# A change to a kernel

A Trainium2 kernel in raw Bass. Each change is traced through the code before it is run; then its result is given, and at the end why.

## The inputs

From the reference program:

~~~python
D_MODEL = 1024
BATCH = 1
SEQ = 256
DEPTH = 2
SSD_EXPAND = 2
SSD_INNER = SSD_EXPAND * D_MODEL
SSD_HEAD_DIM = 64
SSD_HEADS = SSD_INNER // SSD_HEAD_DIM
SSD_GROUPS = 4
SSD_STATE = 128
SSD_CONV = 5
SSD_CHUNK = 128
SSD_CONV_CH = SSD_INNER + 2 * SSD_GROUPS * SSD_STATE
DIFF_HEAD_DIM = 64
DIFF_HEADS = D_MODEL // (2 * DIFF_HEAD_DIM)
DIFF_WIDTH = DIFF_HEADS * 2 * DIFF_HEAD_DIM
Q_BLOCK = 128
ROPE_THETA = 10000.0
MEM_TOKENS = 256
CROSS_HEADS = 4
CROSS_HEAD_DIM = D_MODEL // CROSS_HEADS
CROSS_WIDTH = CROSS_HEADS * CROSS_HEAD_DIM
N_BRANCH = 3
IN_COLS = (SSD_INNER + SSD_CONV_CH + 2 * SSD_HEADS + 4 * DIFF_WIDTH
           + 2 * CROSS_WIDTH + N_BRANCH * D_MODEL)
DEEPNORM_ALPHA = (2 * DEPTH) ** 0.25
DEEPNORM_BETA = (8 * DEPTH) ** -0.25
NORM_EPS = 1e-5
N_META = 16
CONV_GROUPS = 8
CONV_GROUP_DIM = 64
D_CONV = CONV_GROUPS * CONV_GROUP_DIM
CONV_WIDTH = 3
MLA_HEADS = 8
QK_NOPE = 64
QK_ROPE = 32
V_HEAD = 64
Q_LORA = 256
KV_LORA = 128
NEG_INF = -1e30
def setup_inputs(seed=0):
    out = dict(first_inputs(seed))
    for name, value in second_inputs(seed + 1).items():
        if name != "x":
            out[name + "_2"] = value
    return out
def setup_inputs(seed=0):
    import zlib
    import numpy as np
    out = dict(_drawn_inputs(seed))
    spreads = {}
    factors = {'mem': 6.403,
     'conv_b': 8.0,
     'd_skip': 8.0,
     'ssd_norm_w': 8.0,
     'diff_lam': 8.0,
     'diff_norm_w': 8.0,
     'w_mem_kv': 6.037,
     'w_br_cross': 6.103,
     'gate_b': 8.0,
     'ln_g': 3.697,
     'ln_b': 3.611,
     'mix_b_gate_2': 8.0,
     'q_norm_g_2': 8.0,
     'kv_norm_g_2': 8.0}
    for name, (base, spread) in spreads.items():
        noise = np.random.default_rng([zlib.crc32(name.encode()), seed]).standard_normal(out[name].shape)
        drawn = base * np.exp(spread * noise) if base else spread * noise
        out[name] = __import__('jax').numpy.asarray(drawn.astype(out[name].dtype))
    for name, factor in factors.items():
        out[name] = (out[name] * factor).astype(out[name].dtype)
    return out
~~~

## The kernel

This version passes the check below. Parts that the changes do not touch are left out, as marked.

~~~python
import math
from contextlib import ExitStack
import concourse.bass as bass
from concourse import mybir
import numpy as np
F32 = mybir.dt.float32
F32R = mybir.dt.float32r
I32 = mybir.dt.int32
ACT = mybir.ActivationFunctionType
ALU = mybir.AluOpType
AXX = mybir.AxisListType.X
ds = bass.ds
# ... lines 13 to 15 left out
DEPTH = 2
# ... lines 17 to 20 left out
SSD_INNER, SSD_HEADS, GROUPS, HEADS_PER_GROUP = 2048, 32, 4, 8
# ... lines 22 to 25 left out
DQ0 = DT0 + 2 * SSD_HEADS
# ... lines 27 to 132 left out
def build(nc, a):
    ctx = ExitStack()
    with ctx:
# ... lines 136 to 154 left out
        cum_rows = nc.alloc_sbuf_tensor_at("cum_rows", [P, 2 * SEQ], F32R, offset=big_at + 4 * 7168)
# ... lines 156 to 159 left out
        w_dt = sb("w_dt", [P, DEPTH, KT, 2 * SSD_HEADS])
        w_dt_hi = sb("w_dt_hi", [P, DEPTH, KT, 2 * SSD_HEADS], F32R)
        w_dt_lo = sb("w_dt_lo", [P, DEPTH, KT, 2 * SSD_HEADS], F32R)
        dt_bias = sb("dt_bias_b", [P, DEPTH, 64])
        neg_a = sb("neg_a", [P, DEPTH, 64])
        skip_all = sb("skip_all", [P, DEPTH, SSD_HEADS])
# ... lines 166 to 170 left out
        a_tok = sb("a_tok", [P, 2, 64])
        cum_tok = sb("cum_tok", [P, 2, 64])
        head_sel = sb("head_sel", [P, SSD_HEADS], F32R)
# ... lines 174 to 178 left out
        ps = [ctx.enter_context(nc.psum_tensor(f"ps{i}", [P, 512], F32)) for i in range(8)]
# ... lines 180 to 239 left out
        dt_x = view(big, 4096, 8, 128)
# ... lines 241 to 264 left out
        q_rot, q_head = cut(2, TOK2), cut(2, TOK2)
        v2_tok = cut(3, 2 * VH)
        s_m, s_m2 = cut(2, 3 * P), cut(2, TOK2)
        p_h, p_h2, pT = view(scratch, 0, 2, 3 * P), view(scratch, 4 * TOK2, 2, TOK2), view(scratch, 8 * TOK2, 2, 432)
        out_tok = view(big, 0, 2, D)
        ident_in = sem("ident_in")
        x_in = [sem(f"x_half_in{h}") for h in range(2)]
        mem_in = [sem(f"mem_half_in{h}") for h in range(2)]
        pos_in = sem("positions_in")
        tabs_in = sem("tabs_in")
        rows_in = sem("conv_rows_in")
        late_rows_in = sem("late_rows_in")
        w_dt_in = sem("w_dt_in")
        wr = [sem(f"weights_in{i}") for i in range(RAW + 1)]
        hi_ready = sem("weights_hi_ready")
        lo_ready = sem("weights_lo_ready")
        gd = sem("tile_done")
# ... lines 282 to 288 stand in the diff
                 "o_var o_rsq att_ready dg_tanh cg_tanh cs_done cs_max cp_ready cn_ready "
                 "cturned cT_ready cpv_done cross_ready "
                 "y_hi_ready y_split branch_part merged_sum merged_hi merged_ready mean_done centred x_summed off_summed sq_summed sq_ready off_done off_squared var_done var_ready rstd_ready ln_scaled bias_ready x_full "
                 "ff_tanh h_hi_ready h_ready down_part mla_weights conv2_made mla_hi lat_squared lsum_done lvar_ready lrs_ready lat_ready "
                 "krot_done kr_ready q_ready s2_done s2_masked s2_max "
                 "lam_dot lam_exp nega_exp angles_ready p2_ready p2_norm p2_turned p2T_ready pv2_done mla_ready x_out out_turned out_copied_act out_copied_dve")
        S = {n: sem(n) for n in names.split()}
        block = ctx.enter_context(nc.Block())
        def rows(w):
            return w.rearrange("l (k p) c -> l p k c", p=P)
        W = {n: rows(a[n]) for n in ("w_in", "w_mem_kv", "w_br_ssd", "w_br_diff", "w_br_cross", "w_out",
                                     "ffn1_w_up_2", "ffn1_w_down_2", "ffn2_w_up_2", "ffn2_w_down_2", "mix_w_in_2", "w_uq_2",
                                     "w_ukv_2", "w_br_conv_2", "w_br_mla_2", "w_o_2")}
        def wcols(name, l, k0, nk, c, n):
            return W[name][ds(l, 1), :, k0:k0 + nk, ds(c, n)].rearrange("l p k c -> p (l k) c")
        @block.sync
        def _(sp):
            def const_cols(c, n, s):
                sp.dma_start(const[:, c:c + n], a["constants"][:, c:c + n]).then_inc(s, 16)
            def load(s, dst, src):
                sp.dma_start(dst, src).then_inc(s, 16)
            def spread(src):
                return src.unsqueeze(0).to_broadcast([P, src.shape[0]])
# ... lines 312 to 314 left out
            for src, dst, s in ((a["mem"][0], mem_tok, mem_in), (a["x"][0], x_tok, x_in)):
                for h in range(2):
                    c = slice(h * (D // 2), (h + 1) * (D // 2))
                    sp.dma_start(dst[:, :, c], src.rearrange("(t p) d -> p t d", p=P)[:, :, c]).then_inc(s[h], 16)
            def early_params():
                load(rows_in, rows_a[0:PA_ROWS, :, :], a["conv_w"].rearrange("l k (t p) -> (k t) l p", p=P))
                for at, src in ((PB_CONVB, a["conv_b"]), (PB_NORM, a["ssd_norm_w"]), (PB_LNG, a["ln_g"]),
                                (PB_LNB, a["ln_b"]), (PB_DNW, a["diff_norm_w"])):
                    n = src.shape[1] // P
                    load(rows_in, rows_b[at:at + n, :, :], src.rearrange("l (t p) -> t l p", p=P))
                load(rows_in, rows_b[PB_GATE:PB_GATE + 24, :, :], a["gate_b"].rearrange("l b (t p) -> (b t) l p", p=P))
            def late_params():
                const_cols(P, K_INV - P, tabs_in)
                const_cols(K_SUB, P, tabs_in)
                for l in range(DEPTH):
                    load(w_dt_in, w_dt[:, l, :, :], a["w_in"][l].rearrange("(k p) c -> p k c", p=P)[:, :, DT0:DT0 + 64])
                    if l == 0:
                        for dst, src in ((neg_a, a["a_log"]), (dt_bias, a["dt_bias"])):
                            load(params_in, dst.rearrange("p l n -> p (l n)"), spread(src.rearrange("l d h -> (l d h)")))
                        load(params_in, skip_all.rearrange("p l n -> p (l n)"), spread(a["d_skip"].rearrange("l h -> (l h)")))
                        load(params_in, lam_in.rearrange("p l n -> p (l n)"), spread(a["diff_lam"].rearrange("l a b -> (l a b)")))
                for at, src in ((PC_LNG, a["ln_g_2"]), (PC_LNB, a["ln_b_2"]), (PC_GATE, a["mix_b_gate_2"]),
                                (PC_CONV, a["conv_w_2"])):
                    n = src.shape[1] * src.shape[2] // P
                    load(late_rows_in, rows_c[at:at + n, :, :], src.rearrange("l b (t p) -> (b t) l p", p=P))
                for at, src in ((PC_QN, a["q_norm_g_2"]), (PC_KVN, a["kv_norm_g_2"])):
                    n = src.shape[1] // P
                    load(late_rows_in, rows_c[at:at + n, :, :], src.rearrange("l (t p) -> t l p", p=P))
                load(late_rows_in, meta_tok[0:META, 0, :], a["meta_tokens_2"])
            def unit(Q, u, l, *pieces):
# ... lines 345 to 350 left out
                for dst, src in moves:
                    sp.dma_start(dst, src).then_inc(wr[slot], 16)
# ... lines 353 to 357 left out
            for l in range(DEPTH):
                L = l * L1_Q
                for g in range(GROUPS):
# ... lines 361 to 367 left out
                    if g == 0:
                        if l == 0:
                            sp.wait_ge(S["mem_ready"], 4)
# ... lines 371 to 382 left out
                with sp.Fori(0, 4) as i:
# ... lines 384 to 390 left out
            def feed_forward(l, Q, up, down):
                with sp.Fori(0, FT // 2) as i:
                    for u in range(2):
                        cols(Q + i, u, l, up, u * D_FF + i * 256)
                with sp.Fori(0, 2) as i:
                    for u in range(6):
                        cols(Q + i * 3 + DN_Q, u, l, down, (u // 3) * 256 + i * 512, (u % 3) * 8, DOWN_KT[u % 3])
            with sp.Fori(0, DEPTH) as l:
# ... lines 399 to 404 left out
                with sp.Fori(0, 4) as i:
# ... lines 406 to 414 left out
                with sp.Fori(0, 2) as i:
# ... lines 416 to 428 left out
            sp.dma_start(a["out"][0, P:2 * P, 512:D], out_tok[:, 1, 512:D]).then_inc(out_done, 16)
            sp.wait_ge(out_done, 64)
        @block.gpsimd
        def _(pool):
            def add_bias(NL, n):
                pool.wait_ge(S["bias_ready"], NL + 1)
                pool.wait_ge(S["x_ready"], NL * KT + KT + KT)
                for o in range(KT):
                    x = xT[:, o, TOK2 - n:TOK2]
                    m = pool.tensor_tensor(x, x, norm_bias[:, o:o + 1].to_broadcast([P, n]), ALU.add)
                m.then_inc(S["x_full"], 1)
            pool.memset(idle, 0.0).then_inc(S["idle_ready"], 1)
            pool.wait_ge(params_in, 16 * 4)
            for l in range(DEPTH):
                for h in range(2):
                    pool.drain()
                    pool.tensor_copy(skip[h * 64:(h + 1) * 64, l, :],
                                     skip_all[h * 64:(h + 1) * 64, l, :].rearrange("p (t h) -> p h t", h=2)[:, h, :])
            pool.drain()
            pool.sem_inc(S["skip_ready"], 1)
            with pool.Fori(0, DEPTH) as l:
                pool.drain()
# ... lines 451 to 456 stand in the diff
                        pool.wait_ge(S["y_squared"], l * 16 + p * 2 + t + 1)
                        pool.tensor_tensor(y_sum[:, :], y_sum[:, :], y_sq[:, t, :], ALU.add).then_inc(S["sq_added"], 1)
                add_bias(l, SEQ)
            with pool.Fori(0, 3 * DEPTH - 2) as n:
                add_bias(n + DEPTH, TOK2)
            add_bias(4 * DEPTH - 2, SEQ)
        @block.tensor
        def _(pe):
            mm = pe.matmul
            def bank(T, k):
                pe.wait_ge(gf[k % 2], T + k // 2 + 1)
            def tile(T, k, out, pairs):
                bank(T, k)
                n = len(pairs)
                for j, (w, x) in enumerate(pairs):
                    m = mm(out, w, x, start=(j == 0), stop=(j == n - 1))
# ... lines 473 to 494 left out
            def first_three(Q, T, x, ready, n):
# ... lines 496 to 500 left out
                for j in range(KT):
                    pe.wait_ge(S["x_hi_ready"], ready + j + 1)
# ... lines 503 to 506 left out
                    pe.wait_ge(S["x_ready"], ready + j + 1)
# ... lines 508 to 551 left out
            pe.wait_ge(S["idle_ready"], 1)
            idle_products(ps[7], WARM_MEM)
            pe.wait_ge(ident_in, 16)
            turn_tokens(mem_tok, mem_banks, mem_in, "mem_turned")
            idle_products(ps[7], WARM_X)
            turn_tokens(x_tok, x_banks, x_in, "x_turned")
            pe.wait_ge(S["mem_ready"], 1)
            idle_products(ps[5], WARM_W)
            pe.wait_ge(S["mem_ready"], 4)
            def turn_rows():
# ... lines 562 to 567 left out
                m.then_inc(S["rows_turned"], 1)
            def turn_late():
# ... lines 570 to 575 left out
                m.then_inc(S["late_turned"], 1)
            def first_tile():
                bank(0, 0)
                split(0, 0)
                for j in range(KT):
                    pe.wait_ge(S["x_hi_ready"], j + 1)
                    mm(ps[0][:, 0:SEQ], w_hi[:, 0, j, :], x1[0][:, j, :], start=(j == 0), stop=False)
                    mm(ps[0][:, 0:SEQ], w_lo[:, 0, j, :], x1[0][:, j, :], start=False, stop=False)
                    pe.wait_ge(S["x_ready"], j + 1)
# ... lines 585 to 589 left out
                pe.wait_ge(S["xT_ready"], 2)
                pe.wait_ge(tabs_in, 32)
            tri_le, tri_ge = mu[:, 0:P], ml[:, P:2 * P]
            for l in range(DEPTH):
                L, LH = l * L1_Q, l * L1_H + SETUP_H
                def dt_tiles():
                    pe.wait_ge(S["dt_lo_ready"], l + 1)
                    for t in range(2):
                        out = ps[2 + t][:, 0:64]
                        for j in range(KT):
                            xh, xl = [x[:, j, META + t * P:META + (t + 1) * P] for x in (x_hi, x_lo)]
                            wh, wl = [w[:, ds(l, 1), j, :].rearrange("p a c -> p (a c)") for w in (w_dt_hi, w_dt_lo)]
                            mm(out, xh, wh, start=(j == 0), stop=False)
                            mm(out, xh, wl, start=False, stop=False)
                            m = mm(out, xl, wh, start=False, stop=(j == KT - 1))
                        m.then_inc(S["dt_done"], 1)
                def cumulate():
                    pe.wait_ge(S["a_ready"], l + 1)
                    for d, t, parts in ((0, 0, ((tri_le, 0),)), (0, 1, ((ones, 0), (tri_le, 1))),
                                        (1, 1, ((tri_ge, 1),)), (1, 0, ((ones, 1), (tri_ge, 0)))):
                        c = slice(d * SSD_HEADS, (d + 1) * SSD_HEADS)
                        for j, (w, src) in enumerate(parts):
                            mm(ps[4][:, t * 64 + d * SSD_HEADS:t * 64 + (d + 1) * SSD_HEADS], w, a_tok[:, src, c],
                               start=(j == 0), stop=(j == len(parts) - 1))
                    fwd, bwd = slice(0, SSD_HEADS), slice(SSD_HEADS, 2 * SSD_HEADS)
                    rows_out = ps[7][0:SSD_HEADS, :]
                    mm(rows_out[:, 0:SEQ], a_tok[:, 0, fwd], mu, start=True, stop=False)
                    mm(rows_out[:, P:SEQ], a_tok[:, 1, fwd], tri_le, start=False, stop=True)
                    mm(rows_out[:, SEQ:2 * SEQ], a_tok[:, 1, bwd], ml, start=True, stop=False)
                    mm(rows_out[:, SEQ:SEQ + P], a_tok[:, 0, bwd], tri_ge, start=False, stop=True).then_inc(S["row_done"], 1)
                for g in range(GROUPS):
                    Q, T, G = L + g * 4 + A_Q, LH + g * 8 + A_H, l * GROUPS + g
                    if g == 0:
                        if l == 0:
                            first_tile()
                        else:
                            first_three(Q, T, x1, l * KT, SEQ)
                        dt_tiles()
                    for k in range(3 if g == 0 else 0, 9):
                        if l == g == 0 and k == 3:
                            pe.wait_ge(S["rows_free"], 1)
                        proj(Q, T, k, k, x1, own=ps[5] if g == 0 and k == 3 else None)
                        if l == g == 0 and k == 5:
                            pe.wait_ge(S["xT_ready"], 4)
# ... lines 634 to 645 stand in the diff
                            m = pe.transpose(ps[4 + 3 * t][:, j * P:(j + 1) * P], xbc[:, j, t * P:(t + 1) * P], ident)
                        m.then_inc(S["xs_turned"], 1)
                    pe.wait_ge(S["conv_ready"], G * 6 + 6)
# ... lines 649 to 654 stand in the diff
                        h = g * HEADS_PER_GROUP + j
                        sel = head_sel[:, h:h + 1].to_broadcast([P, P])
                        mm(ps[2 + j % 2][:, :], sel, cum_rows[:, :], start=True, stop=True).then_inc(S["bc_done"], 1)
                    def head_pair(p):
                        if p >= 2:
                            pe.wait_ge(S["y_gated"], G * 4 + p - 1)
                        if p == 0:
                            pe.wait_ge(S["xdt_ready"], G + 1)
                        pe.wait_ge(S["w_ready"], G * 8 + 2 * p + 2)
                        b = ps[4 + 2 * (p % 2)]
                        for n, (d, t, w, q) in enumerate(((0, 0, slice(0, 256), slice(0, SEQ)), (0, 1, slice(256, 384), slice(P, SEQ)),
                                                          (1, 0, slice(384, 512), slice(0, P)), (1, 1, slice(512, 768), slice(0, SEQ)))):
                            for e in range(2):
                                j = 2 * p + e
                                m = mm(b[e * 64:(e + 1) * 64, q], x_dt[:, 2 * d + t, j * 64:(j + 1) * 64], decay[:, j % 4, w],
                                       start=(n == 0), stop=(n == 3), skip_group_check=True)
                                if n == 3:
# ... lines 672 to 767 left out
                with pe.Fori(0, 4) as i:
# ... lines 769 to 810 left out
            def feed_forward(f, Q, T, NL, x, size):
                first_three(Q, T, x, NL * KT, size)
                proj(Q, T, 3, 3, x, size, own=ps[5])
                with pe.Fori(0, FT // 2 - 1) as i:
# ... lines 815 to 834 left out
            for l in range(DEPTH):
# ... lines 836 to 851 left out
                with pe.Fori(0, 4) as i:
# ... lines 853 to 921 left out
        def _(act):
            def fn(out, in_, f, **kw):
                return act.activation(out, in_, f, **kw)
            def copy(out, in_, scale=1.0):
                return act.activation(out, in_, ACT.Copy, scale=scale)
# ... lines 927 to 929 left out
            def split(Q, p):
# ... lines 931 to 936 left out
                copy(w_hi[:, p % PARTS, :, :], raw_at(slot)[:, :, (p % 2) * P:(p % 2 + 1) * P]).then_inc(hi_ready, 1)
# ... lines 938 to 942 left out
            def first_squares(NL, b_col, params, n):
                copy(norm_bias[:, :], params[:, ds(b_col, KT)]).then_inc(S["bias_ready"], 1)
# ... lines 945 to 952 left out
            def layer_norm(NL, eps, n, last_split, final=False):
# ... lines 954 to 961 left out
                for o in range(KT):
                    act.wait_ge(S["ln_scaled"], NL * KT + o + 1)
                    fn(x_hi[:, o, c], xT[:, o, c], ACT.Identity, bias=norm_bias[:, o:o + 1]).then_inc(S["x_hi_ready"], 1)
# ... lines 965 to 967 left out
            for b in range(4):
                act.wait_ge(S["mem_turned"], b + 1)
                copy(mem_hi[:, 2 * b:2 * b + 2, :], pair(mem_banks[b])).then_inc(S["mem_hi_ready"], 1)
            act.wait_ge(S["angles_ready"], 1)
            fn(sinT[:, :], red[:, 0, :], ACT.Sin)
            fn(cosT[:, :], red[:, 1, :], ACT.Sin).then_inc(S["rope_ready"], 1)
            def x_first(b):
                act.wait_ge(S["x_turned"], b + 1)
                copy(x_hi[:, 2 * b:2 * b + 2, META:TOK2], pair(x_banks[b])).then_inc(S["x_hi_ready"], 2)
# ... lines 977 to 980 left out
            act.wait_ge(S["rows_turned"], 1)
            at = 0
            for dst, pieces in ((pa_all, ((0, PA_ROWS, 0.5),)),
                                (pb_all, ((PB_CONVB, PB_NORM, 0.5), (PB_NORM, PB_GATE, 1.0), (PB_GATE, PB_LNG, 0.5), (PB_LNG, PB_ROWS, 1.0)))):
                n = dst.shape[2]
                for lo, hi, s in pieces:
                    m = copy(dst[:, :, lo:hi], ps[5][:, at:at + DEPTH * n].rearrange("p (l n) -> p l n", l=DEPTH)[:, :, lo:hi], s)
                at += DEPTH * n
            m.then_inc(S["rows_free"], 1)
            act.wait_ge(tabs_in, 32)
            def dt_weights(l):
                act.wait_ge(w_dt_in, 16 * DEPTH)
                copy(w_dt_hi[:, l, :, :], w_dt[:, l, :, :]).then_inc(S["dt_hi_ready"], 1)
            def small_params():
                act.wait_ge(params_in, 16 * 4)
                fn(neg_a[:, :, :], neg_a[:, :, :], ACT.Exp).then_inc(S["nega_exp"], 1)
                copy(head_sel[2 * SSD_HEADS:P, :], const[2 * SSD_HEADS:P, K_ID:K_ID + SSD_HEADS])
                for r in (0, SSD_HEADS):
                    m = copy(head_sel[r:r + SSD_HEADS, :], const[r:r + SSD_HEADS, K_ID + r:K_ID + r + SSD_HEADS])
                m.then_inc(S["sel_ready"], 1)
                act.wait_ge(S["lam_dot"], 1)
                fn(stats[:, 4:8], stats[:, 0:4], ACT.Exp).then_inc(S["lam_exp"], 1)
            def x_copy(b):
                act.wait_ge(S["x_ready"], KT)
                copy(xT[:, 2 * b:2 * b + 2, META:TOK2], pair(x_banks[b])).then_inc(S["xT_ready"], 1)
            def late_copies():
                act.wait_ge(S["late_turned"], 1)
                for lo, hi, s in ((0, PC_GATE, 1.0), (PC_GATE, PC_CONV, 0.5), (PC_CONV, PC_ROWS, 1.0)):
                    copy(pc_all[:, :, lo:hi], ps[4][:, 0:DEPTH * PC_ROWS].rearrange("p (l n) -> p l n", l=DEPTH)[:, :, lo:hi], s)
                meta = ps[4][:, SEQ:SEQ + KT * META].rearrange("p (f s) -> p f s", f=KT)
                copy(xT[:, :, 0:META], meta)
                copy(x_hi[:, :, 0:META], meta).then_inc(S["late_free"], 1)
# ... lines 1013 to 1015 left out
            for l in range(DEPTH):
                L, LH = l * L1_Q, l * L1_H + SETUP_H
                turned_layers = l + 1
                for g in range(GROUPS):
                    Q, T, G = L + g * 4 + A_Q, LH + g * 8 + A_H, l * GROUPS + g
                    def conv_tanh(j):
                        act.wait_ge(S["conv_acc"], G * 6 + j + 1)
# ... lines 1023 to 1026 left out
                    copy(conv_in[:, :, 0:2], zeros)
                    copy(conv_in[:, :, 2 + SEQ:4 + SEQ], zeros)
                    for j in range(6):
                        done(T, j)
                        bank = {2: ps[6], 3: ps[5]}.get(j, ps[j % 2]) if g == 0 else ps[j % 2]
                        copy(conv_in[:, j, 2:2 + SEQ], bank[:, 0:SEQ]).then_inc(gf[j % 2], 1)
                        act.drain()
                        first = g * 4 + j if j < 4 else g + 16 + 4 * (j - 4)
                        fn(xbc[:, j, :], conv_in[:, j, 0:SEQ], ACT.Identity, scale=taps[:, ds(l * PA_ROWS + first, 1)],
                           bias=pb_[:, ds(l * PB_ROWS + first + PB_CONVB, 1)]).then_inc(S["first_tap"], 1)
# ... lines 1037 to 1042 left out
                            if j in (2, 3):
                                x_copy(j)
                            if j == 5:
                                late_copies()
                        if g == 0 and j == 2:
                            act.wait_ge(S["dt_pre"], l + 1)
                            fn(dt_x[:, 2, :], dt_x[:, 1, :], ACT.Exp).then_inc(S["dt_exp"], 1)
                    def z_tile(j):
                        done(T, 6 + j)
                        copy(z_silu[:, j, :], ps[j % 2][:, 0:SEQ])
                        if j >= 2:
                            act.wait_ge(S["conv_ready"], G * 6 + j + 3)
                        fn((z_t if j < 2 else xbc_t)[:, j % 2, :], ps[j % 2][:, 0:SEQ], ACT.Tanh, scale=0.5).then_inc(gf[j % 2], 1)
                        split(Q, 6 + j + 4)
                    z_tile(0)
                    conv_tanh(5)
                    z_tile(1)
                    z_tile(2)
                    if g == 0:
                        act.wait_ge(S["row_done"], l + 1)
                        copy(cum_rows[0:SSD_HEADS, :], ps[7][0:SSD_HEADS, :]).then_inc(S["row_hi"], 1)
                        copy(cum_tok[:, :, :].rearrange("p t h -> p (t h)"), ps[4][:, 0:2 * 64]).then_inc(S["cum_ready"], 1)
                        act.drain()
                    cuts = ((0, 0, slice(0, 256), slice(0, 256)), (0, 1, slice(256, 384), slice(128, 256)),
                            (1, 0, slice(384, 512), slice(256, 384)), (1, 1, slice(512, 768), slice(256, 512)))
                    def decays(j):
                        act.wait_ge(S["bc_done"], G * 8 + j + 1)
                        for d, t, to, of in cuts:
                            at = d * SSD_HEADS + g * HEADS_PER_GROUP + j
                            m = fn(expo[:, j % 2, to], ps[2 + j % 2][:, of], ACT.Relu, scale=-1.0, bias=cum_tok[:, t, at:at + 1])
                        m.then_inc(S["expo_ready"], 1)
                        act.drain()
                        if j >= 4:
                            act.wait_ge(S["y_done"], G * 8 + j - 3)
                        fn(decay[:, j % 4, :], expo[:, j % 2, :], ACT.Exp, scale=-1.0).then_inc(S["decay_ready"], 1)
                    def gate(j):
                        done(T, 10 + j)
                        fn(gate1[:, ds(g * 6 + j, 1), :].rearrange("p a s -> p (a s)"), ps[j % 2][:, 0:SEQ], ACT.Tanh, scale=0.5,
                           bias=pb_[:, ds(l * PB_ROWS + g * 6 + (PB_GATE + j), 1)]).then_inc(gf[j % 2], 1)
                        split(Q, 10 + j + 4)
                    def square_y(p):
                        act.wait_ge(S["y_gated"], G * 4 + p + 1)
# ... lines 1085 to 1099 left out
                def y_first(c):
                    copy(y_hi[:, 4 * c:4 * c + 4, :], y_all[:, 4 * c:4 * c + 4, :]).then_inc(S["y_hi_ready"], 1)
                for i in range(4):
                    Q, T, N = L + i * 4 + B_Q, LH + i * 8 + B_H, l * 4 + i
                    def evac(k, out, scale=1.0):
                        done(T, k)
                        copy(out, ps[k % 2][:, 0:SEQ], scale).then_inc(gf[k % 2], 1)
# ... lines 1107 to 1129 left out
                    if i == 0:
                        act.wait_ge(S["ssq_done"], l + 1)
                        copy(rs_ssd[:, 0, :], ps[7][:, 0:SEQ]).then_inc(S["ssd_sum"], 1)
# ... lines 1133 to 1143 left out
                    for h in range(2):
                        act.wait_ge(S["mix_turned"], N * 2 + h + 1)
                        copy(p_mixT[h].rearrange("p a b -> p (a b)"), ps[6 + h][:, :]).then_inc(S["mixT_ready"], 1)
# ... lines 1147 to 1161 left out
                    copy(pcT.rearrange("p a b -> p (a b)"), ps[5][:, :]).then_inc(S["cT_ready"], 1)
# ... lines 1163 to 1176 left out
                for i in range(4):
# ... lines 1178 to 1189 left out
                    copy(x_hi[:, ds(i * 2, 2), META:TOK2], m_sum).then_inc(S["merged_hi"], 1)
# ... lines 1191 to 1200 left out
            def feed_forward(f, Q, T, NL, b_col, size, final=False):
                def hidden_hi(i, j):
                    act.wait_ge(gf[j], T + i * 2 + 3)
                    copy(h_hi[:, ds(i * 2 + j, 1), 0:size].rearrange("p a s -> p (a s)"), ff_h[:, j, 0:size]).then_inc(S["h_hi_ready"], 1)
# ... lines 1205 to 1213 left out
                with act.Fori(1, FT // 2) as i:
# ... lines 1215 to 1238 left out
            for l in range(DEPTH):
# ... lines 1240 to 1243 left out
                def evac(T, k, out, scale=1.0, m=P, bank=None):
                    done(T, k)
                    copy(out, (bank or ps[k % 2])[0:m, 0:TOK2], scale).then_inc(gf[k % 2], 1)
# ... lines 1247 to 1264 left out
                for i in range(4):
                    Q, T, N = L + i + M3_Q, LH + i * 5 + M3_H, l * 4 + i
                    def gate(j):
                        done(T, 6 + j)
                        fn(gate2[:, i * 4 + j, 0:size], ps[j % 2][:, 0:size], ACT.Tanh, scale=0.5,
                           bias=pc_[:, ds(row + i * 4 + (PC_GATE + j), 1)]).then_inc(gf[j % 2], 1)
                    for h in range(2):
                        done(T, h)
                        copy(q_head[0:QD, h, :], ps[h][0:QD, 0:TOK2], MLA_SCALE)
                        copy(q_rot[NOPE:QD, h, :], ps[h][QD:P, 0:TOK2], MLA_SCALE).then_inc(gf[h], 1)
# ... lines 1275 to 1277 left out
                    copy(v2_tok[:, 0, :], ps[0][:, 0:2 * VH]).then_inc(gf[0], 1)
                    done(T, 5)
                    copy(v2_tok[:, 1, :], ps[1][:, 0:2 * VH])
                    copy(v2_tok[0:META, 2, :], ps[1][0:META, 2 * VH:4 * VH]).then_inc(gf[1], 1)
# ... lines 1282 to 1291 left out
                    for h in range(2):
                        gate(2 + h)
                        act.wait_ge(S["p2_turned"], N * 2 + h + 1)
                        copy(pT[:, h, 0:2 * TOK2 - P], ps[6 + h][:, 0:2 * TOK2 - P])
                        copy(pT[0:META, h, 2 * TOK2 - P:2 * TOK2 - P + META],
# ... lines 1297 to 1299 left out
                    if i < 3:
                        t = (slice(0, 1), slice(1, 2), slice(2, 4))[i]
                        copy(y2_hi[:, t, :], y_conv[:, t, :])
                    split(Q, 6)
                    act.wait_ge(S["pv2_done"], N + 1)
                    copy(y2_hi[:, ds(i + 4, 1), :].rearrange("p a s -> p (a s)"), ps[2][:, 0:TOK2]).then_inc(S["mla_hi"], 1)
                    split(Q, 7)
                for q in range(4):
# ... lines 1308 to 1311 left out
                    copy(x_hi[:, 2 * q:2 * q + 2, TOK2 - size:TOK2], m_sum2[:, :, 0:size]).then_inc(S["merged_hi"], 1)
# ... lines 1313 to 1323 left out
            def out_copy(k):
                act.wait_ge(S["out_turned"], k + 1)
                copy(out_tok[:, k % 2, (k // 2) * 512:(k // 2 + 1) * 512], out_bank[k][:, :]).then_inc(S["out_copied_act"], 1)
# ... lines 1327 to 1332 left out
        def _(v):
            tt, ts, stt = v.tensor_tensor, v.tensor_scalar, v.scalar_tensor_tensor
# ... lines 1335 to 1341 left out
            def flat(x):
                return x.rearrange("p a s -> p (a s)")
# ... lines 1344 to 1356 left out
            ts(an, red[:, 2, :], const[:, K_INV:K_INV + 1], None, ALU.mult)
            v.drain()
            ts(red[:, 2, :], an, 1.0 / TWO_PI, MAGIC, ALU.mult, ALU.add)
            v.drain()
            ts(red[:, 3, :], red[:, 2, :], -MAGIC, None, ALU.add)
            for c in (C1, C2, C3):
                v.drain()
                stt(an, red[:, 3, :], -c, an, ALU.mult, ALU.add)
            v.drain()
            ts(red[:, 0, :], an, PI_DOWN, -PI_DOWN, ALU.min, ALU.max)
            ts(red[:, 2, :], an, math.pi / 2, -TWO_PI, ALU.is_gt, ALU.mult)
            v.drain()
            stt(red[:, 1, :], an, math.pi / 2, red[:, 2, :], ALU.add, ALU.add)
            v.drain()
            ts(red[:, 1, :], red[:, 1, :], PI_DOWN, -PI_DOWN, ALU.min, ALU.max).then_inc(S["angles_ready"], 1)
            def pair(bank):
                return bank[:, :].rearrange("p (f s) -> p f s", f=2)
            for b in range(4):
                v.wait_ge(S["mem_hi_ready"], b + 1)
                t = slice(2 * b, 2 * b + 2)
                tt(mem_lo[:, t, :], pair(mem_banks[b]), mem_hi[:, t, :].bitcast(F32), ALU.subtract).then_inc(S["mem_ready"], 1)
            def x_rest(b):
                v.wait_ge(S["x_hi_ready"], 2 * b + 2)
                t = slice(2 * b, 2 * b + 2)
                tt(x_lo[:, t, META:TOK2], pair(x_banks[b]), xh_f[:, t, META:TOK2], ALU.subtract).then_inc(S["x_ready"], 2)
# ... lines 1382 to 1386 left out
            def dt_weights(l):
                v.wait_ge(S["dt_hi_ready"], l + 1)
                tt(w_dt_lo[:, l, :, :], w_dt[:, l, :, :], w_dt_hi[:, l, :, :].bitcast(F32), ALU.subtract).then_inc(S["dt_lo_ready"], 1)
# ... lines 1390 to 1395 left out
            def lam_factors():
                v.wait_ge(S["lam_exp"], 1)
                for l in range(DEPTH):
                    ts(lam[:, l, 2:3], stats[:, 5 + 2 * l:6 + 2 * l], -LAMBDA_INIT[l], None, ALU.add)
# ... lines 1400 to 1403 left out
            def meta_rest():
                v.wait_ge(S["late_free"], 1)
# ... lines 1406 to 1408 left out
            def sum_tile(T, NL, o, scale, n, third=None):
# ... lines 1410 to 1413 left out
                if o < SUB:
                    stt(xT[:, o, c], xT[:, o, c], scale, p, ALU.mult, ALU.add).then_inc(gf[o % 2], 1)
# ... lines 1416 to 1423 left out
            def centre(NL, scale, n):
# ... lines 1425 to 1427 left out
                stt(t, t, scale, wide(ps[2][:, 0:n], KT - SUB), ALU.mult, ALU.subtract)
# ... lines 1429 to 1443 left out
            def layer_norm(NL, g_col, b_col, params, n, last_split, final=False):
# ... lines 1445 to 1448 left out
                def scaled(o):
                    stt(xT[:, o, c], xT[:, o, c], params[:, ds(g_col + o, 1)], rstd[:, 0:n], ALU.mult,
                        ALU.mult).then_inc(S["ln_scaled"], 1)
                def lower(o):
                    v.wait_ge(S["x_hi_ready"], NL * KT + KT + o + 1)
                    stt(x_lo[:, o, c], xT[:, o, c], params[:, ds(b_col + o, 1)], xh_f[:, o, c], ALU.add,
                        ALU.subtract).then_inc(S["x_ready"], 1)
# ... lines 1456 to 1483 left out
                scaled(5)
                lower(4)
                scaled(6)
                lower(5)
                scaled(7)
                lower(6)
                lower(7)
                last_split()
            v.wait_ge(tabs_in, 32)
            for l in range(DEPTH):
                L, LH = l * L1_Q, l * L1_H + SETUP_H
                def dt_exponent():
                    bias_l = flat(dt_bias[:, ds(l, 1), :])
                    for t in range(2):
                        v.wait_ge(S["dt_done"], l * 2 + t + 1)
                        tt(dt_x[:, 0, t * 64:(t + 1) * 64], ps[2 + t][:, 0:64], bias_l, ALU.add)
# ... lines 1500 to 1527 stand in the diff
                        m = tt(a_tok[:, t, :], dt_tok[:, t, :], nega_l, ALU.mult)
                    m.then_inc(S["a_ready"], 1)
                for g in range(GROUPS):
                    Q, T, G = L + g * 4 + A_Q, LH + g * 8 + A_H, l * GROUPS + g
                    def conv(j):
                        first = g * 4 + j if j < 4 else g + 16 + 4 * (j - 4)
                        v.wait_ge(S["first_tap"], G * 6 + j + 1)
                        c = xbc[:, j, :]
                        tap = lambda n: taps[:, ds(l * PA_ROWS + first + n * CONV_TILES, 1)]
                        for n in range(1, CONV_TAPS):
                            if n > 1:
                                v.drain()
                            m = stt(c, conv_in[:, j, n:n + SEQ], tap(n), c, ALU.mult, ALU.add)
                        m.then_inc(S["conv_acc"], 1)
                    def conv_silu(j):
                        v.wait_ge(S["conv_tanh"], G * 6 + j + 1)
                        stt(xbc[:, j, :], xbc_t[:, j % 2, :], 1.0, xbc[:, j, :], ALU.add, ALU.mult).then_inc(S["conv_ready"], 1)
                    def z_silu_tile(j):
                        read(T, 6 + j)
                        stt(z_silu[:, j, :], (z_t if j < 2 else xbc_t)[:, j % 2, :], 1.0, z_silu[:, j, :], ALU.add, ALU.mult)
                    for j in range(6):
                        conv(j)
                        split(Q, j + 4)
                        if j:
                            conv_silu(j - 1)
                        if g == 0 and j == 1:
                            dt_exponent()
                        if g == 0 and j == 3:
# ... lines 1556 to 1561 stand in the diff
                    if g == 0:
                        v.wait_ge(S["row_hi"], l + 1)
                        tt(cum_rows[SSD_HEADS:2 * SSD_HEADS, :], ps[7][0:SSD_HEADS, :], cum_rows[0:SSD_HEADS, :].bitcast(F32),
                           ALU.subtract).then_inc(S["row_ready"], 1)
                    for t in range(2):
                        v.wait_ge(S["xs_turned"], G * 2 + t + 1)
                        for d in range(2):
                            first = d * SSD_HEADS + g * HEADS_PER_GROUP
                            dt_wide = dt_tok[:, t, first:first + HEADS_PER_GROUP].unsqueeze(2).to_broadcast([P, HEADS_PER_GROUP, 64])
                            m = tt(x_dt[:, 2 * d + t, :].rearrange("p (h c) -> p h c", c=64),
                                   ps[4 + 3 * t][:, :].rearrange("p (h c) -> p h c", c=64), dt_wide, ALU.mult)
                    m.then_inc(S["xdt_ready"], 1)
                    v.wait_ge(S["cb_done"], G + 1)
                    tt(cb[:, 0:256], ps[6][:, 0:256], mu, ALU.mult)
                    tt(cb[:, 256:384], ps[6][:, 384:512], mu[:, 0:P], ALU.mult)
                    tt(cb[:, 384:512], ps[6][:, 0:128], ml[:, P:2 * P], ALU.mult)
                    tt(cb[:, 512:768], ps[6][:, 256:512], ml, ALU.mult)
                    v.drain()
                    def weigh(j):
                        v.wait_ge(S["decay_ready"], G * 8 + j + 1)
                        tt(decay[:, j % 4, :], decay[:, j % 4, :], cb, ALU.mult).then_inc(S["w_ready"], 1)
                    def gate_y(p):
                        v.drain()
                        v.wait_ge(S["y_done"], G * 8 + 2 * p + 2)
                        stt(y_tmp, xbc[:, p, :], skip.rearrange("p l t -> p (l t)")[:, ds(l * 16 + (g * 4 + p), 1)],
                            ps[4 + 2 * (p % 2)][:, 0:SEQ], ALU.mult, ALU.add)
                        v.drain()
                        stt(flat(y_ssd[:, ds(g * 4 + p, 1), :]), y_tmp, 0.5, z_silu[:, p, :], ALU.mult,
                            ALU.mult).then_inc(S["y_gated"], 1)
                    if l == g == 0:
                        v.wait_ge(S["skip_ready"], 1)
# ... lines 1593 to 1601 left out
                if l == 0:
                    v.wait_ge(S["rope_ready"], 1)
# ... lines 1604 to 1606 left out
                    v.wait_ge(S["xT_ready"], 4)
# ... lines 1608 to 1611 left out
                def norm_y(j):
                    y = y_ssd[:, j, :]
                    stt(y, y, pb_[:, ds(l * PB_ROWS + (PB_NORM + j), 1)], rs_ssd[:, 0, :], ALU.mult, ALU.mult)
                for i in range(4):
# ... lines 1616 to 1631 left out
                    for h in range(2):
# ... lines 1633 to 1636 left out
                        ts(stats[:, r + 2:r + 4], stats[:, r + 2:r + 4], lam[:, ds(l, 1), 0], None, ALU.mult)
                        v.drain()
                        for t in range(2):
                            ts(prob[2 * h + 1][:, t, :], prob[2 * h + 1][:, t, :], stats[:, r + 2 + t:r + 3 + t], None, ALU.mult)
                        v.drain()
                        for t in range(2):
                            m = stt(prob[2 * h][:, t, :], prob[2 * h][:, t, :], stats[:, r + t:r + t + 1], prob[2 * h + 1][:, t, :],
# ... lines 1644 to 1655 left out
                    def silu_gate(k, e, t_buf, out, ready):
                        v.wait_ge(S[ready], N * 2 + e + 1)
                        stt(out[:, e, :], t_buf[:, e, :], 1.0, ps[k % 2][:, 0:SEQ], ALU.add, ALU.mult).then_inc(gf[k % 2], 1)
# ... lines 1659 to 1670 left out
                    for t in range(2):
                        m = ts(pc[:, t, :], pc[:, t, :], stats[:, 28 + t:29 + t], None, ALU.mult)
# ... lines 1673 to 1680 left out
                    ts(o_n, ps[3][:, :], 1.0 / P, NORM_EPS, ALU.mult, ALU.add)
# ... lines 1682 to 1687 left out
                    stt(o_n, ps[2][:, :], pb_[:, ds(l * PB_ROWS + PB_DNW, 1)], o_rs, ALU.mult, ALU.mult)
                    v.drain()
                    stt(flat(y_diff[:, ds(i * 2, 2), :]), o_n, lam[:, ds(l, 1), 1], flat(dg), ALU.mult,
                        ALU.mult).then_inc(S["att_ready"], 1)
                    v.wait_ge(S["cpv_done"], N + 1)
                    stt(flat(y_cross[:, ds(i * 2, 2), :]), ps[4][:, :], 0.5, flat(cg_s), ALU.mult, ALU.mult).then_inc(S["cross_ready"], 1)
# ... lines 1694 to 1697 left out
                for i in range(4):
# ... lines 1699 to 1705 left out
                    for b in range(3):
                        for o in range(2):
                            done(T, 2 * b + o)
                            stt(part[:, 2 * b + o, :], flat(gate1[:, ds(i * 2 + b * KT + o, 1), :]), 1.0, ps[o][:, 0:SEQ],
# ... lines 1710 to 1719 left out
                    tt(x_lo[:, ds(i * 2, 2), META:TOK2], m_sum, xh_f[:, ds(i * 2, 2), META:TOK2], ALU.subtract).then_inc(S["merged_ready"], 1)
# ... lines 1721 to 1731 left out
            def feed_forward(f, Q, T, NL, g_col, b_col, size, final=False):
                def gated(i, j):
                    v.wait_ge(S["ff_tanh"], f * FT + i * 2 + j + 1)
                    stt(ff_g[:, j, 0:size], ff_t[:, j, 0:size], 1.0, ps[j][:, 0:size], ALU.add, ALU.mult).then_inc(gf[j], 1)
# ... lines 1736 to 1738 left out
                def hidden_lo(i, j):
                    v.wait_ge(S["h_hi_ready"], f * FT + i * 2 + j + 1)
                    tt(flat(h_lo[:, ds(i * 2 + j, 1), 0:size]), ff_h[:, j, 0:size], flat(hh_f[:, ds(i * 2 + j, 1), 0:size]),
# ... lines 1742 to 1754 left out
                with v.Fori(1, FT // 2) as i:
# ... lines 1756 to 1777 left out
            for l in range(DEPTH):
# ... lines 1779 to 1785 left out
                ts(lat_rs[:, 0, :], ps[2][:, 0:TOK2], 1.0 / 256, RMS_EPS, ALU.mult, ALU.add)
                ts(lat_rs[:, 1, :], ps[3][:, 0:TOK2], 1.0 / 128, RMS_EPS, ALU.mult, ALU.add)
# ... lines 1788 to 1800 left out
                for k in range(3):
                    m = stt(lat[:, k, :], lat_raw[:, k, :], pc_[:, ds(row + (PC_QN + k), 1)], lat_rs[:, k // 2, :], ALU.mult, ALU.mult)
# ... lines 1803 to 1806 left out
                def convolve(tiles):
                    for n in range(3):
                        v.drain()
                        for k in tiles:
                            tap = pc_[:, ds(row + (PC_CONV + 4 * n + k), 1)]
                            if n == 0:
                                ts(y_conv[:, k, :], cu[:, k, 0:TOK2], tap, None, ALU.mult)
                            else:
                                stt(y_conv[:, k, :], cu[:, k, n:n + TOK2], tap, y_conv[:, k, :], ALU.mult, ALU.add)
# ... lines 1816 to 1826 left out
                for i in range(4):
# ... lines 1828 to 1846 left out
                    for h in range(2):
# ... lines 1848 to 1852 left out
                        ts(p_h[:, h, 0:P], p_h[:, h, 0:P], stats[:, w:w + 1], None, ALU.mult)
                        ts(p_h[:, h, P:3 * P], p_h[:, h, P:3 * P], stats[:, w + 1:w + 2], None, ALU.mult)
                        ts(p_h2[0:META, h, :], p_h2[0:META, h, :], stats[0:META, w + 2:w + 3], None, ALU.mult).then_inc(S["p2_norm"], 1)
# ... lines 1856 to 1860 left out
                    tt(flat(y2_lo[:, ds(i + 4, 1), :]), ps[2][:, 0:TOK2], flat(mla_f[:, ds(i, 1), :]), ALU.subtract).then_inc(S["mla_ready"], 1)
# ... lines 1862 to 1867 left out
                for q in range(4):
                    Q, T = L + q // 2 + M4_Q, LH + q // 2 * 4 + M4_H
                    v.drain()
                    for n in range(4):
# ... lines 1872 to 1875 left out
                        stt(part2[:, n, 0:size], gate2[:, b * KT + 2 * q + o, 0:size], 1.0, m4_bank[n][:, 0:size], ALU.add,
# ... lines 1877 to 1918 left out
~~~

## The check

Each version is built for the chip and then run in the instruction-level simulator with its race detector on. The run must end, and the outputs must be finite and agree with the reference within bounds. A version can fail by a data race, a semaphore race, a deadlock, NaN or inf, wrong values, a read of memory that it has not written, or a refusal by the build. The simulator fills memory that was never written with NaN and refuses most reads of bytes that still belong to an earlier tile.

## Change 1, to the kernel above

~~~diff
--- before.py
+++ after.py
@@ -282,7 +282,7 @@
         gf = [sem(f"bank_free{i}") for i in range(2)]
         out_done = sem("out_done")
         params_in = sem("params_in")
-        names = ("idle_ready skip_ready mem_turned mem_ready x_turned xT_ready rows_turned rows_free late_turned late_free dt_hi_ready dt_lo_ready x_hi_ready mem_hi_ready rope_ready x_ready dt_done dt_pre dt_exp a_ready row_done row_hi row_ready cum_ready sel_ready rows_cleared first_tap conv_acc "
+        names = ("idle_ready skip_ready mem_turned mem_ready x_turned xT_ready rows_turned rows_free late_turned late_free dt_hi_ready dt_lo_ready x_hi_ready mem_hi_ready rope_ready x_ready dt_done dt_pre dt_exp dt_squared dt_series a_ready row_done row_hi row_ready cum_ready sel_ready rows_cleared first_tap conv_acc "
                  "conv_tanh conv_ready xs_turned xdt_ready cb_done bc_done expo_ready decay_ready w_ready y_done "
                  "y_gated y_squared sq_added ssq_done ssd_sum ssd_rs ssd_ready "
                  "rot_done qk_ready s_done s_max p_ready mix_ready mix_turned mixT_ready pv_done o_squared osum_done "
@@ -451,6 +451,16 @@
                 pool.memset(cum_rows[2 * SSD_HEADS:P, :].bitcast(F32), 0.0).then_inc(S["rows_cleared"], 1)
                 pool.drain()
                 pool.memset(y_sum[:, :], 0.0)
+                s1, s2, series = dt_x[:, 4, :], dt_x[:, 5, :], dt_x[:, 6, :]
+                pool.wait_ge(S["dt_squared"], l + 1)
+                pool.drain()
+                pool.tensor_scalar(series, s2, 1.0 / 17, None, ALU.mult)
+                for c, x in ((15, s2), (13, s2), (11, s2), (9, s2), (7, s2), (5, s2), (3, s2), (1, s1)):
+                    pool.drain()
+                    pool.tensor_scalar(series, series, 1.0 / c, None, ALU.add)
+                    pool.drain()
+                    m = pool.tensor_tensor(series, series, x, ALU.mult)
+                m.then_inc(S["dt_series"], 1)
                 with pool.Fori(0, 4 * GROUPS // 2) as p:
                     for t in range(2):
                         pool.drain()
@@ -634,12 +644,6 @@
                             turn_late()
                     if l == g == 0:
                         pe.wait_ge(S["late_free"], 1)
-                    if g == 0:
-                        cumulate()
-                    if g == 0:
-                        pe.wait_ge(S["cum_ready"], l + 1)
-                        pe.wait_ge(S["row_ready"], l + 1)
-                        pe.wait_ge(S["rows_cleared"], l + 1)
                     pe.wait_ge(S["conv_ready"], G * 6 + 4)
                     for t in range(2):
                         for j in range(4):
@@ -649,6 +653,11 @@
                     for t in range(2):
                         m = mm(ps[6][:, t * SEQ:(t + 1) * SEQ], xbc[:, 4, t * P:(t + 1) * P], xbc[:, 5, :], start=True, stop=True)
                     m.then_inc(S["cb_done"], 1)
+                    if g == 0:
+                        cumulate()
+                        pe.wait_ge(S["cum_ready"], l + 1)
+                        pe.wait_ge(S["row_ready"], l + 1)
+                        pe.wait_ge(S["rows_cleared"], l + 1)
                     def spread_rows(j):
                         if j >= 2:
                             pe.wait_ge(S["expo_ready"], G * 8 + j - 1)
@@ -1500,28 +1509,23 @@
                     v.drain()
                     stt(dt_x[:, 1, :], dt_x[:, 0, :], -1.0, dt_x[:, 0, :], ALU.mult, ALU.min).then_inc(S["dt_pre"], 1)
                 def dt_softplus():
-                    nega_l = flat(neg_a[:, ds(l, 1), :])
                     if l == 0:
                         v.wait_ge(S["nega_exp"], 1)
                         ts(neg_a[:, :, :], neg_a[:, :, :], -1.0, None, ALU.mult)
                     v.wait_ge(S["dt_exp"], l + 1)
-                    u, s, s2, p_ = dt_x[:, 2, :], dt_x[:, 4, :], dt_x[:, 5, :], dt_x[:, 6, :]
+                    u, s, s2 = dt_x[:, 2, :], dt_x[:, 4, :], dt_x[:, 5, :]
                     ts(dt_x[:, 3, :], u, 2.0, None, ALU.add)
                     v.drain()
                     v.reciprocal(dt_x[:, 3, :], dt_x[:, 3, :])
                     v.drain()
                     tt(s, u, dt_x[:, 3, :], ALU.mult)
                     v.drain()
-                    tt(s2, s, s, ALU.mult)
-                    v.drain()
-                    ts(p_, s2, 1.0 / 17, None, ALU.mult)
-                    for c in (15, 13, 11, 9, 7, 5, 3):
-                        v.drain()
-                        stt(p_, p_, 1.0 / c, s2, ALU.add, ALU.mult)
-                    v.drain()
-                    stt(p_, p_, 1.0, s, ALU.add, ALU.mult)
+                    tt(s2, s, s, ALU.mult).then_inc(S["dt_squared"], 1)
                     ts(dt_x[:, 7, :], dt_x[:, 0, :], 0.0, None, ALU.max)
-                    v.drain()
+                def dt_steps():
+                    nega_l = flat(neg_a[:, ds(l, 1), :])
+                    p_ = dt_x[:, 6, :]
+                    v.wait_ge(S["dt_series"], l + 1)
                     stt(flat(dt_tok[:, :, :]), p_, 2.0, dt_x[:, 7, :], ALU.mult, ALU.add)
                     v.drain()
                     for t in range(2):
@@ -1556,6 +1560,8 @@
                             dt_softplus()
                     split(Q, 10)
                     conv_silu(5)
+                    if g == 0:
+                        dt_steps()
                     split(Q, 11)
                     split(Q, 12)
                     z_silu_tile(0)
~~~

### Trace

1. The diff by hunk.
   - Names: adds semaphores `dt_squared` and `dt_series`.
   - Pool: after `memset(y_sum)`, per layer, waits `dt_squared >= l+1`. It evaluates the series in `dt_x[:, 6, :]` from `dt_x[:, 4, :]` and `dt_x[:, 5, :]`, then increments `dt_series`.
   - PE: removes `cumulate()` and the waits on `cum_ready`, `row_ready`, `rows_cleared` from in front of the `xs_turned` transposes.
   - PE: puts the same call and waits after the matmuls that increment `cb_done`, before `spread_rows`. Banks: `ps[4]`, `ps[7]`, `ps[6]`.
   - Vector: `dt_softplus` ends at the square, with a `dt_squared` increment, and at `dt_x[:, 7, :]`. The rest becomes `dt_steps`, which waits `dt_series >= l+1`.
   - Vector: `dt_steps()` runs after `conv_silu(5)` when g == 0.

2. Semaphore counts. `dt_squared` rises once per layer, on Vector's `tt(s2, s, s, ALU.mult)`. Pool waits for 1 at l=0 and 2 at l=1. `dt_series` rises once per layer on the last product, and Vector waits for 1 and then 2. Each semaphore has one incrementing engine and one waiting engine, so no other increment can meet either wait.

3. Does Pool compute the old polynomial? It starts with s2/17. For c=15 it adds 1/15 and multiplies by s2; the same follows for 13 down to 3. The last pair (1, s1) adds 1 and multiplies by s. The removed lines gave `(p + 1/c) * s2` for 15 down to 3, then `(p + 1) * s`. The series is the same, and `dt_steps` still doubles it.

4. Are Pool's operands ordered? `tt(s, ...)` is followed by `v.drain()` before the square, and the increment sits on the square, so both s and s2 have landed when Pool passes its wait. Pool drains before each dependent operation. All operands are SBUF float32 tiles over the same partitions, so no PSUM access by GpSimd arises. Pool's write to `dt_x[:, 6, :]` follows the Vector point from which the old code wrote those bytes. While Pool works, the printed Vector softplus code writes only `dt_x[:, 7, :]`, a separate slice. These accesses are ordered by `dt_squared` and `dt_series`.

5. `dt_x[:, 7, :]` lost its immediate drain. Between that write and its read in `dt_steps`, Vector runs `conv(4)` and `conv(5)`, each with `v.drain()` between taps. The negation of `neg_a` is covered by the same drains. Other occupants of that part of `big` during j=4 and 5 are set up in left-out lines, so no claim is made about them.

6. Does the new handoff lock up? Pool has set `skip_ready` before its layer loop, and `rows_cleared` precedes the wait. Vector reaches `dt_squared` in the j == 3 call, needing `dt_exp` from Scalar at j == 2 and no Pool progress in that layer. `a_ready` then comes after `conv_silu(5)`. PE waits for `conv_ready >= G*6+4` before the transposes; the matmuls read `xbc` tiles 4 and 5, and then `cumulate` waits for `a_ready`. Nothing in that printed chain waits on PE's later work, so no cycle shows.

7. What do the moved PE instructions write? The transposes go to `ps[4 + 3 * t]`: t=0 fills `ps[4]` columns 0 to 511 and t=1 fills `ps[7]` columns 0 to 511, on all 128 partitions. `cumulate` writes `ps[4][:, t*64 + ...]`, covering columns 0 to 127 on 128 partitions, and `rows_out = ps[7][0:SSD_HEADS, :]`, covering partitions 0 to 31 and all 512 columns. Formerly `cumulate` came first and PE waited on `cum_ready` and `row_ready`, so its results had been copied out before the transposes reused both banks. Now the transposed x lies there first and `cumulate` writes on top. Is x consumed before that?

8. Vector at l=0, g=0. The only reader of the transposed x is `ps[4 + 3 * t][:, :].rearrange(...)` times `dt_wide`, the product that makes `x_dt`. Ahead of it in Vector's program stands `v.wait_ge(S["row_hi"], l + 1)`. `row_hi` is incremented by Scalar's copy of `ps[7][0:SSD_HEADS, :]`, which waits for `row_done >= l+1`. `row_done` is on the last matmul of `cumulate`. Vector's queue is strict FIFO, and the wait holds everything behind it. So the chain is transposes, cb products, `cumulate`, `row_done`, `row_hi`, and only then the read of x. PE matmuls complete in program order, as the Trainium skill's TensorE page states, so `cumulate` has landed by then on every schedule. The wait `xs_turned >= G*2+t+1` passes, since it counted transposes whose results have since been overwritten.

9. Which data are wrong at g=0? For t=0, columns 0 to 127 of `ps[4]` hold cumulative sums instead of x. With 64 columns per head, heads 0 and 1 have wrong `x_dt` for tokens 0 to 127, both directions. For t=1, partitions 0 to 31 of `ps[7]` hold head rows of cumulative sums, so tokens 128 to 159 are wrong for all eight heads of the group. The `start=True` flags overwrite rather than add, so these are finite numbers. At l=1 the same happens; at g=1 to 3 `cumulate` does not run and the banks are intact.

10. Does some wait save the values? PE's waits on `cum_ready`, `row_ready` and `rows_cleared` come after `cumulate`, and `xdt_ready` is checked only in `head_pair(0)`. No printed wait makes `cumulate` wait for `xdt_ready`, and such a wait would be circular with `row_hi`. The overwrite therefore stands.

11. Would a race be reported first? The two writes to `ps[4]` and `ps[7]` are both by PE, in order. Vector's reads follow `row_done` through `row_hi`, so no write is unordered with them. One pair is loose: Scalar's `cum_tok` copy from `ps[4]` follows its `row_hi` copy, while Vector, after `row_hi`, makes the low `cum_rows` part from `ps[7]` and then reads `ps[4]`. The PSUM page counts two reads by different engines in one bank and quadrant as a collision. Vector's 512-column pass comes before its `ps[4]` read, against a 128-column Scalar copy, so an overlap is unlikely. It is a possibility behind a certain fault.

12. Weighing. The Pool series and its handoff are sound. The moved `cumulate` certainly destroys part of the transposed x in both layers before its only read, feeding wrong `x_dt` into `head_pair` and the SSD branch. The errors cover whole heads and 32 tokens, too much to expect within the bounds. The forecast is finite but wrong outputs, with a reported read-against-read bank conflict on `ps[4]` as the lesser possibility.

Verdict before the run: it gives wrong values (chance of passing: 3 in 100).

### Result

The version failed with a data race.

~~~text
PsumBankConflict: PSUM bank conflict (core 0): DVE READ(ps4) and the earlier Activation READ(ps4) both use PSUM bank 4, partitions 0-31, and nothing orders them: the earlier instruction is Activation instruction #72 and engine DVE is only synchronized with Activation instructions through #71.
Prior Instruction I-16031 : ACT Activation out=[dt.float32@cum_tok_set:[[128, 128], [1, 128]]] in=[dt.float32@ps4_set:[[512, 128], [1, 128]], 0, 1, 0] func=ActivationFunctionType.Copy  update:S[cum_ready]++1
Current Instruction I-19723 : DVE TensorTensor wait:S[xs_turned]>=1 out=[dt.float32@scratch_set+5144:[[10368, 128], [1, 512]]] in=[dt.float32@ps4_set:[[512, 128], [1, 512]], dt.float32@dt_tok_set:[[128, 128], [1, 8], [0, 64]]] op=AluOpType.mult 
~~~

## Trying a fix

Step 11 names this pair: Scalar's `cum_tok` copy (I-16031) against Vector's `x_dt` product (I-19723), both reading `ps4`. Steps 7 to 10 give the overwrite behind it. `cumulate` needs a wait on `xdt_ready`, and Vector's `row_hi` block must follow that increment, removing step 10's circle.

~~~diff
--- before.py
+++ after.py
@@ -655,4 +655,5 @@
                     m.then_inc(S["cb_done"], 1)
                     if g == 0:
+                        pe.wait_ge(S["xdt_ready"], G + 1)
                         cumulate()
                         pe.wait_ge(S["cum_ready"], l + 1)
@@ -1566,8 +1567,4 @@
                     split(Q, 12)
                     z_silu_tile(0)
-                    if g == 0:
-                        v.wait_ge(S["row_hi"], l + 1)
-                        tt(cum_rows[SSD_HEADS:2 * SSD_HEADS, :], ps[7][0:SSD_HEADS, :], cum_rows[0:SSD_HEADS, :].bitcast(F32),
-                           ALU.subtract).then_inc(S["row_ready"], 1)
                     for t in range(2):
                         v.wait_ge(S["xs_turned"], G * 2 + t + 1)
@@ -1578,4 +1575,8 @@
                                    ps[4 + 3 * t][:, :].rearrange("p (h c) -> p h c", c=64), dt_wide, ALU.mult)
                     m.then_inc(S["xdt_ready"], 1)
+                    if g == 0:
+                        v.wait_ge(S["row_hi"], l + 1)
+                        tt(cum_rows[SSD_HEADS:2 * SSD_HEADS, :], ps[7][0:SSD_HEADS, :], cum_rows[0:SSD_HEADS, :].bitcast(F32),
+                           ALU.subtract).then_inc(S["row_ready"], 1)
                     v.wait_ge(S["cb_done"], G + 1)
                     tt(cb[:, 0:256], ps[6][:, 0:256], mu, ALU.mult)
~~~

Vector now finishes reading the transposed x before PE overwrites `ps[4]` and `ps[7]`, and Scalar's copies follow `row_done`. The products need only `dt_tok` and the earlier transposes, so the new PE wait closes no printed cycle. Vector's next `ps[4]` read follows PE's `cum_ready` wait. The remaining risk is an occupant of `big` or scratch set up in left-out lines, now meeting the longer life of `dt_x` or the earlier `x_dt` write. A pass is likely. Chance of passing: 87 in 100.

The patched version passed the check.

The run confirms that the patched order builds, ends and agrees with the reference; it was not run on a chip. The patch cures the fault: the wait keeps x whole until `x_dt` is made, and it also orders the two reads, since Scalar's copy follows `row_done` and so `cumulate`. The moved block lets that wait be met. What else lies in `big` and scratch is set up in left-out lines, so for those bytes the evidence is the passing run. By the code the `row_hi` block could also stand after the `cb` products, which read only `ps[6]`. No run tested either half alone.

## Why change 1 failed

The rule that decides this is that two engines may not use one PSUM bank and quadrant with nothing ordering them. The Trainium skill's PSUM page supports it, since reads against reads on one bank and quadrant also collide.

In the kernel before the change, PE waited for `cum_ready` ahead of the transposes, so `xs_turned` implied that Scalar's copy was done. The move removed that implication.

A chip would be harmed. A real overlap of the two reads raises `PSUM_COLLISION` and mostly returns wrong data, though whether they overlap in time was not measured. By the code the overwritten x is wrong on every schedule.

The trace in hindsight. Step 11 named the exact pair and then dismissed it: "so an overlap is unlikely". It assumed that the check needs the reads to coincide. A race detector asks whether a wait orders the two accesses, and the printed lines show that none does, on any schedule.

Step 12 then called it a "lesser possibility" behind the wrong values. Both faults were certain. The race is met at the read itself in layer 0, while values are compared at the end.

Steps 7 to 9 stand in the printed code, though the failing run did not reach a comparison of values. The patched version does not have that fault. Step 10 was right that a wait on `xdt_ready` would be circular with `row_hi` as the lines stood. The circle goes once Vector waits for `row_hi` after the `x_dt` products. Step 7 had even noted that PE used to wait for `cum_ready` before the banks were reused.

To carry over. When waits move past the producer whose semaphore had carried them, check for each other engine that reads or writes the same PSUM bank and quadrant whether a wait still covers its last instruction there, not one issued just before it. A missing order is a fault for the detector however short the possible overlap.
